# Two-layer hybrid backbone with attention, gated linear recurrence, and MLP

A Trainium2 kernel in Tile, and a series of changes to it. Each change is traced through the code, then its result is given.

The kernel runs two layers over 1,024 tokens (tiles 0 and 1 of 512 columns) and 256 context tokens (tile 2), with features on the partitions. Each layer projects Q, K, V and recurrence inputs from a modulated norm, runs four recurrence chunks, then full (branch a) and banded (branch b) attention, an output projection and an MLP; operands of the large matmuls are split into float32r high and low parts. Python generators emit the work, and `weave`, `chain`, `take` and `run` fix the order in which their steps enter the code. Tiles come from SBUF pools with tags "u" (48 slots), "c" (24, for tile 2), "p" (19), "raw", "hi" and "lo", and from PSUM tags "mm" (3), "sc" (4) and "pv" (1); Q, K and most features pass through the DRAM scratch tiles `qd`. Dependencies between engines are tracked per tile, weights follow the list `plan`, and a tile waits for a slot of its tag in the order of first writes.

## The inputs

The reference program's inputs, by name, type and shape:

~~~text
x: float32 [1, 1024, 1024]
c: float32 [1, 1024]
ctx: float32 [1, 256, 1024]
c_ctx: float32 [1024]
w_mod: float32 [2, 1024, 6144]
b_mod: float32 [2, 6144]
g_pre_mix: float32 [2, 1024]
g_post_mix: float32 [2, 1024]
g_pre_mlp: float32 [2, 1024]
g_post_mlp: float32 [2, 1024]
w_in: float32 [2, 1024, 2048]
g_q_a: float32 [2, 64]
g_k_a: float32 [2, 64]
sink_b: float32 [2, 4]
conv_w: float32 [2, 4, 512]
conv_b: float32 [2, 512]
lru_w_a: float32 [2, 2, 8, 64, 64]
lru_b_a: float32 [2, 2, 512]
lru_w_i: float32 [2, 2, 8, 64, 64]
lru_b_i: float32 [2, 2, 512]
lru_lambda: float32 [2, 2, 512]
w_out: float32 [2, 1024, 1024]
w_mlp_in: float32 [2, 1024, 4096]
w_mlp_out: float32 [2, 4096, 1024]
~~~

## The kernel

This version passes the check below.

~~~python
from contextlib import ExitStack
import numpy as np
import concourse.bass as bass
import concourse.tile as tile
from concourse import mybir
from concourse._compat import with_exitstack
F32 = mybir.dt.float32
F32R = mybir.dt.float32r
AF = mybir.ActivationFunctionType
ALU = mybir.AluOpType
AX = mybir.AxisListType
PSUM = bass.MemoryType.PSUM
DRAM = bass.MemoryType.DRAM
P = 128
DM = 1024
SEQ = 1024
CTX = 256
DEPTH = 2
KD = DM // P
DFF = 4096
NFF = DFF // P
GRID_W = 64
HD = 64
ROPE_BASE = 10000.0
EPS = 1e-6
NEG = -1e30
LN_HALF = float(np.log(0.5))
J = 6
QKC = ((2, "ka", True, 1), (6, "kb", False, 0), (0, "a0", True, 0), (1, "a1", True, 0),
       (4, "b0", False, 0), (5, "b1", False, 0))
XGR = (8, 9, 12, 10, 13, 11, 14, 15)
AHEAD = {"in": 2, "v": 2, "out": 2, "w1": 1, "w2": 1}
LO_DVE = ("in", "v")
SQ_POOL = (2, 5, 7)
PRE_POOL = (2, 4, 6)
TOK = (512, 512, 256)
CT = 2
XR0, GR0 = 8, 12
SHUF = [(i + 16) % 32 for i in range(32)]
@with_exitstack
def tile_hybrid_backbone(ctx: ExitStack, tc: tile.TileContext, x, ctxt, cc, w_mod, b_mod, gains,
                         w_in, w_v, gqk, sink, conv, lruw, lrub, lam, w_out, w1, w2,
                         cos, sin, bmask, ident, blk, sel, out):
    nc = tc.nc
    const = ctx.enter_context(tc.tile_pool(name="const", bufs=1))
    dram = ctx.enter_context(tc.tile_pool(name="scratch", bufs=1, space=DRAM))
    upool = ctx.enter_context(tc.tile_pool(name="u", bufs=48))
    cpool = ctx.enter_context(tc.tile_pool(name="c", bufs=24))
    ppool = ctx.enter_context(tc.tile_pool(name="p", bufs=19))
    rawp = ctx.enter_context(tc.tile_pool(name="raw", bufs=3))
    wsp = ctx.enter_context(tc.tile_pool(name="wsp", bufs=3))
    small = ctx.enter_context(tc.tile_pool(name="small", bufs=2))
    ps_mm = ctx.enter_context(tc.tile_pool(name="ps_mm", bufs=3, space=PSUM))
    ps_sc = ctx.enter_context(tc.tile_pool(name="ps_sc", bufs=4, space=PSUM))
    ps_pv = ctx.enter_context(tc.tile_pool(name="ps_pv", bufs=1, space=PSUM))
    vec = nc.vector
    gp = nc.gpsimd
    mm = nc.tensor.matmul
    nosync = mybir.DependencyInfo(mybir.DependencyClass.NoSync, mybir.DependencyReason.DATA)
    tset = {AF.Exp: "natural_log_exp_and_others", AF.Ln: "natural_log_exp_and_others",
            AF.Tanh: "gelu_apprx_tanh_and_others", AF.Gelu_apprx_tanh: "gelu_apprx_tanh_and_others"}
    win = {"set": None, "load": None, "ins": []}
    def act(out, in_, func, **kw):
        want = tset.get(func)
        if want is not None and want != win["set"]:
            ld = nc.scalar.preload_act_table_set(want)
            for i in win["ins"]:
                tc.add_manual_dep(ld.ins, i.name, nosync, reason="table set")
            win.update(set=want, load=ld.ins, ins=[])
        r = nc.scalar.activation(out, in_, func, **kw)
        if want is not None:
            tc.add_manual_dep(r.ins, win["load"].name, nosync, reason="table set")
            win["ins"].append(r.ins)
        return r
    def weave(*pairs):
        live = [[g, rate, 0.0] for g, rate in pairs]
        while live:
            it = min(live, key=lambda v: v[2])
            it[2] += 1.0 / it[1]
            try:
                next(it[0])
            except StopIteration:
                live.remove(it)
                continue
            yield
    def chain(*gens):
        for g in gens:
            yield from g
    def run(g):
        for _ in g:
            pass
    def f(ap):
        return ap.bitcast(F32)
    def utile(tt, dt=F32, name="ut"):
        if tt == CT:
            return cpool.tile([P, CTX], dt, tag="c", name=name + "c")
        return upool.tile([P, 512], dt, tag="u", name=name)
    def ptile(n=512, dt=F32, name="pt"):
        return ppool.tile([P, n], dt, tag="p", name=name)
    def mmtile(n=512, name="mmt"):
        return ps_mm.tile([P, n], F32, tag="mm", name=name)
    def sctile(n=512, name="sct"):
        return ps_sc.tile([P, n], F32, tag="sc", name=name)
    def load_const(src, shape, name):
        t = const.tile(shape, F32, name=name)
        nc.sync.dma_start(out=t, in_=src)
        return t
    cc_sb = load_const(cc, [P, KD, 2], "cc_sb")
    lam_sb = load_const(lam, [P, DEPTH * 2 * 4], "lam_sb")
    H, xt0, rs0 = {}, {}, {}
    def x_in(tt, k):
        if tt == CT:
            return ctxt[:, k, :]
        return x[:, k, 512 * tt:512 * tt + 512]
    def start_x(tt):
        xt0[tt] = [utile(tt, name="xt") for k in range(KD)]
        for k in range(KD):
            nc.sync.dma_start(out=xt0[tt][k], in_=x_in(tt, k))
    start_x(2)
    start_x(0)
    bm_sb = load_const(b_mod, [P, DEPTH, 48, 2], "bm_sb")
    g_sb = load_const(gains, [P, DEPTH, 4, KD], "g_sb")
    sel_sb = load_const(sel, [P, 2], "sel_sb")
    id_sb = load_const(ident, [P, P], "id_sb")
    blk_sb = load_const(blk, [P, P], "blk_sb")
    gqk_sb = load_const(gqk, [P, DEPTH, 2], "gqk_sb")
    sink_sb = load_const(sink, [P, DEPTH, 4], "sink_sb")
    conv_sb = load_const(conv, [P, DEPTH, 4, 5], "conv_sb")
    lrub_sb = load_const(lrub, [P, DEPTH, 2, 2, 4], "lrub_sb")
    mask_sb = load_const(bmask, [P, 384], "mask_sb")
    kc = const.tile([P, 3], F32, name="kc")
    vec.memset(kc[:, 0:1], EPS)
    vec.memset(kc[:, 1:2], 1e-37)
    vec.memset(kc[:, 2:3], LN_HALF)
    c_eps, c_tiny, c_half = kc[:, 0:1], kc[:, 1:2], kc[:, 2:3]
    mean_sb = const.tile([P, P], F32, name="mean_sb")
    vec.memset(mean_sb, 1.0 / DM)
    ones_sb = const.tile([P, HD], F32, name="ones_sb")
    vec.memset(ones_sb, 1.0)
    scol = const.tile([P, KD, 32], F32, name="scol")
    gp.memset(scol, 0.0)
    csig = const.tile([P, KD, 2], F32, name="csig")
    act(csig, cc_sb, AF.Tanh, scale=0.5)
    vec.scalar_tensor_tensor(csig, csig, 1.0, cc_sb, ALU.add, ALU.mult)
    vec.tensor_scalar(scol[:, :, 0:2], csig, 0.5, None, ALU.mult)
    nl = DEPTH * 8
    sp = const.tile([P, 6, nl], F32, name="sp")
    ab, th, e, z, z2, ser = (sp[:, i, :] for i in range(6))
    vec.tensor_scalar(ab, lam_sb, -1.0, None, ALU.mult)
    vec.tensor_tensor(ab, ab, lam_sb, ALU.max)
    act(th, ab, AF.Tanh, scale=1.0 / 32.0)
    vec.tensor_scalar(z, th, 1.0, None, ALU.add)
    vec.reciprocal(z, z)
    vec.tensor_scalar(e, th, -1.0, 1.0, ALU.mult, ALU.add)
    vec.tensor_tensor(e, e, z, ALU.mult)
    for _ in range(4):
        vec.tensor_tensor(e, e, e, ALU.mult)
    vec.tensor_scalar(z, e, 2.0, None, ALU.add)
    vec.reciprocal(z, z)
    vec.tensor_tensor(z, z, e, ALU.mult)
    vec.tensor_tensor(z2, z, z, ALU.mult)
    vec.memset(ser, 1.0 / 19.0)
    for n in range(17, 0, -2):
        vec.tensor_tensor(ser, ser, z2, ALU.mult)
        vec.tensor_scalar(ser, ser, 1.0 / n, None, ALU.add)
    vec.tensor_tensor(ser, ser, z, ALU.mult)
    vec.tensor_scalar(th, lam_sb, -1.0, 0.0, ALU.mult, ALU.max)
    nsp = const.tile([P, DEPTH, 2, 4], F32, name="nsp")
    vec.scalar_tensor_tensor(th, ser, 2.0, th, ALU.mult, ALU.add)
    vec.tensor_scalar(nsp.rearrange("p a b c -> p (a b c)"), th, -4.0, None, ALU.mult)
    def rstd_of(ps, n):
        l = ptile(n, name="rl")
        act(l, ps, AF.Ln, bias=c_eps)
        y0 = ptile(n, name="ry0")
        act(y0, l, AF.Exp, scale=-0.5)
        vec.scalar_tensor_tensor(l, ps, EPS, y0, ALU.add, ALU.mult)
        vec.scalar_tensor_tensor(l, l, -0.5, y0, ALU.mult, ALU.mult)
        vec.scalar_tensor_tensor(y0, l, 1.5, y0, ALU.add, ALU.mult)
        return y0
    def sum_squares(tiles, n, res):
        acc = [None, None]
        for k, t in enumerate(tiles):
            s = ptile(n, name="sq")
            act(s, t, AF.Square)
            i = 1 if k in SQ_POOL else 0
            if acc[i] is None:
                acc[i] = s
            else:
                (gp if i else vec).tensor_tensor(acc[i], acc[i], s, ALU.add)
            yield
        if acc[1] is not None:
            vec.tensor_tensor(acc[0], acc[0], acc[1], ALU.add)
        ps = mmtile(n, "ssq")
        mm(ps, mean_sb, acc[0], start=True, stop=True)
        res.append(rstd_of(ps, n))
        yield
    for tt in (2, 0):
        rs0[tt] = []
        run(sum_squares(xt0[tt], TOK[tt], rs0[tt]))
    lrubh = const.tile([P, DEPTH, 2, 2, 4], F32, name="lrubh")
    gp.tensor_scalar(lrubh, lrub_sb, 0.5, None, ALU.mult)
    sink8 = const.tile([P, DEPTH, 4], F32, name="sink8")
    gp.tensor_scalar(sink8, sink_sb, 8.0, None, ALU.mult)
    idr_sb = const.tile([P, P], F32R, name="idr_sb")
    vec.tensor_copy(idr_sb, id_sb)
    mc = const.tile([P, 4, P], F32R, name="mc")
    gp.memset(f(mc), 0.0)
    mods = [const.tile([P, 48, 2], F32, name=f"mods{l}") for l in range(DEPTH)]
    def mod_block(l, b, early=False):
        pg = mmtile(256, "pg")
        for hf in range(2):
            if early:
                raws = [upool.tile([P, 2, 256], F32, tag="u", name="rawe") for _ in range(2)]
                for i, r in enumerate(raws):
                    nc.sync.dma_start(out=r, in_=w_mod[l, b, hf, :, 2 * i:2 * i + 2, :])
                cols = [raws[k // 2][:, k % 2, :] for k in range(4)]
            else:
                raw = rawp.tile([P, 4, 256], F32, tag="raw", name="rawm")
                nc.sync.dma_start(out=raw, in_=w_mod[l, b, hf])
                cols = [raw[:, k, :] for k in range(4)]
            for k in range(4):
                mm(pg[32 * k:32 * k + 32, :], scol[:, 4 * hf + k, :], cols[k],
                   start=(hf == 0), stop=(hf == 1), skip_group_check=True)
        mod_finish()
        rs = small.tile([P, 256], F32, tag="rs", name="rs")
        act(rs, pg, AF.Copy)
        modp.append((l, b, rs))
    modp = []
    def mod_finish():
        while modp:
            l, b, rs = modp.pop()
            pt = mmtile(4, "ptm")
            for i in range(2):
                mm(pt[:, 2 * i:2 * i + 2], rs[:, P * i:P * i + P], sel_sb, start=True, stop=True,
                   skip_group_check=True)
            vec.tensor_tensor(mods[l][:, 2 * b:2 * b + 2, :], pt.rearrange("p (a b) -> p a b", a=2),
                              bm_sb[:, l, 2 * b:2 * b + 2, :], ALU.add)
    coef = [const.tile([P, 4, KD, 2], F32, name=f"coef{l}") for l in range(DEPTH)]
    def make_coef(l, j, k0=0, k1=KD):
        which, gi, plus = ((1, 0, 1.0), (2, 1, 0.0), (4, 2, 1.0), (5, 3, 0.0))[j]
        for s in range(2):
            vec.scalar_tensor_tensor(coef[l][:, j, k0:k1, s], mods[l][:, 8 * which + k0:8 * which + k1, s], plus,
                                     g_sb[:, l, gi, k0:k1], ALU.add, ALU.mult)
    def co(l, j, k, tt):
        s = 1 if tt == CT else 0
        return coef[l][:, j, k, s:s + 1]
    def shift(l, which, k, tt):
        s = 1 if tt == CT else 0
        return mods[l][:, 8 * which + k, s:s + 1]
    xs = [[dram.tile([P, TOK[tt]], F32, name=f"xs{tt}_{k}") for k in range(KD)] for tt in range(3)]
    plan = []
    for l in range(DEPTH):
        plan += [("in", l, c, 0) for c, *_ in QKC]
        plan += [("in", l, c, 0) for c in XGR]
        plan += [("v", l, 0, 0), ("v", l, 1, 0)]
        plan += [("in", l, c, 1) for c, *_ in QKC]
        plan += [("out", l, n, g) for g in range(2) for n in range(KD)]
        seq = list(range(NFF)) + list(range(J)) * (2 if l < DEPTH - 1 else 1)
        for i in range(len(seq) + 1):
            if i < len(seq):
                plan.append(("w1", l, seq[i], i))
            if i:
                plan.append(("w2", l, seq[i - 1], i - 1))
    wq = {"next": 0, "dma": None}
    wt = {}
    def issue_w():
        if wq["next"] >= len(plan):
            return
        kind, l, i, _ = key = plan[wq["next"]]
        wq["next"] += 1
        src = {"in": w_in, "v": w_v, "out": w_out, "w1": w1, "w2": w2}[kind][l, i]
        shape = [P, 4, 256] if kind == "v" else [P, KD, P]
        raw = rawp.tile(shape, F32, tag="raw", name="raw")
        wq["dma"] = nc.sync.dma_start(out=raw, in_=src).ins
        hi = wsp.tile(shape, F32R, tag="hi", name="whi")
        act(hi, raw, AF.Copy)
        lo = wsp.tile(shape, F32R, tag="lo", name="wlo")
        (vec if kind in LO_DVE else gp).tensor_tensor(lo, raw, f(hi), ALU.subtract)
        wt[key] = (hi, lo)
    def weight(*key):
        ahead = plan.index(key) + AHEAD[key[0]]
        while wq["next"] <= min(ahead, len(plan) - 1):
            issue_w()
        return wt.pop(key)
    def late(dma):
        if wq["dma"] is not None:
            tc.add_manual_dep(dma.ins, wq["dma"].name, nosync, reason="behind the weights")
    def dense(ps, w, xin):
        hi, lo = w
        n = len(xin)
        for k in range(n):
            xh, xl = xin[k]
            mm(ps, hi[:, k, :], xh, start=(k == 0), stop=False)
            mm(ps, hi[:, k, :], xl, start=False, stop=False)
            mm(ps, lo[:, k, :], xh, start=False, stop=(k == n - 1))
    def prenorm(l, j, which, tt, xt, dst, rstd=None):
        n = TOK[tt]
        if rstd is None:
            rstd = []
            yield from sum_squares(xt, n, rstd)
        rstd = rstd[0]
        h = dst[tt] = []
        for k in range(KD):
            hi = utile(tt, F32R, "hhi")
            lo = utile(tt, F32R, "hlo")
            if k in PRE_POOL:
                gp.tensor_tensor(xt[k], xt[k], rstd, ALU.mult)
                act(xt[k], xt[k], AF.Identity, scale=co(l, j, k, tt), bias=shift(l, which, k, tt))
                act(hi, xt[k], AF.Copy)
                gp.tensor_tensor(lo, xt[k], f(hi), ALU.subtract)
            else:
                vec.scalar_tensor_tensor(xt[k], xt[k], co(l, j, k, tt), rstd, ALU.mult, ALU.mult)
                act(hi, xt[k], AF.Identity, bias=shift(l, which, k, tt))
                vec.scalar_tensor_tensor(lo, xt[k], shift(l, which, k, tt), f(hi), ALU.add, ALU.subtract)
            h.append((hi, lo))
            yield
    def postnorm(l, j, tt, y, src, dst):
        n = TOK[tt]
        rstd = []
        yield from sum_squares(y, n, rstd)
        rstd = rstd[0]
        for k in range(KD):
            xr = ptile(n, name="xres")
            late(nc.sync.dma_start(out=xr, in_=src(tt, k)))
            gp.tensor_tensor(y[k], y[k], rstd, ALU.mult)
            vec.scalar_tensor_tensor(y[k], y[k], co(l, j, k, tt), xr, ALU.mult, ALU.add)
            if dst is not None:
                nc.sync.dma_start(out=dst(tt, k), in_=y[k])
            yield
    def x_scr(tt, k):
        return xs[tt][k]
    def x_out(tt, k):
        return out[:, k, 512 * tt:512 * tt + 512]
    pre0 = [prenorm(0, 0, 0, tt, xt0[tt], H, rs0[tt]) for tt in (2, 0)]
    for b in range(4):
        mod_block(0, b, early=True)
        mod_block(0, 4 + b, early=True)
        mod_finish()
        make_coef(0, 0, 2 * b, 2 * b + 2)
        for pg in pre0:
            next(pg)
            next(pg)
    for pg in pre0:
        run(pg)
    def first_chain():
        start_x(1)
        yield
        yield from prenorm(0, 0, 0, 1, xt0[1], H)
    chain_last = first_chain()
    for l in range(DEPTH):
        wc = l < DEPTH - 1
        order = (2, 0, 1)
        outs = order if wc else (0, 1)
        first = (0,)
        last = (2, 1) if wc else (1,)
        qd = {(nm, tt): dram.tile([P, TOK[tt]], F32, name=f"q{nm}_{l}_{tt}")
              for nm in ("a0", "a1", "ka", "b0", "b1", "kb", "f0", "f1", "f2", "f3", "f4", "f5", "f6", "f7") for tt in range(3)}
        modq = list(range(8, 24)) if l == 0 else []
        pend = []
        def flush(q):
            while q:
                q.pop(0)()
        def inproj(chunk, tts, evac, rnd=0):
            w = weight("in", l, chunk, rnd)
            for tt in tts:
                ps = mmtile(TOK[tt], "zin")
                dense(ps, w, H[tt])
                rest = evac(tt, ps)
                flush(pend)
                if rest is not None:
                    pend.append(rest)
                yield
            if modq:
                mod_block(0, modq.pop(0))
        XR, XC, HS, GR = {}, {}, {}, {}
        def lru(c):
            w = [conv_sb[:, l, c, j:j + 1] for j in range(4)]
            cb = conv_sb[:, l, c, 4:5]
            graw = ptile(name="graw").rearrange("p (g j) -> p g j", g=4)
            gp.memset(graw, 0.0)
            for b in range(2):
                late(nc.sync.dma_start(out=graw[64 * b:64 * b + 64, :, 64 * b:64 * b + 64], in_=lruw[l, c, b]))
            ghi = ptile(dt=F32R, name="ghi").rearrange("p (g j) -> p g j", g=4)
            act(ghi, graw, AF.Copy)
            glo = ptile(dt=F32R, name="glo").rearrange("p (g j) -> p g j", g=4)
            gp.tensor_tensor(glo, graw, f(ghi), ALU.subtract)
            xsplit = {}
            for tt in order:
                n = TOK[tt]
                xin = XR[c, tt]
                o = utile(tt, name="xc")
                vec.tensor_scalar(o, xin, w[2], cb, ALU.mult, ALU.add)
                vec.scalar_tensor_tensor(o[:, 2:n], xin[:, 0:n - 2], w[0], o[:, 2:n], ALU.mult, ALU.add)
                vec.scalar_tensor_tensor(o[:, 1:n], xin[:, 0:n - 1], w[1], o[:, 1:n], ALU.mult, ALU.add)
                vec.scalar_tensor_tensor(o[:, 0:n - 1], xin[:, 1:n], w[3], o[:, 0:n - 1], ALU.mult, ALU.add)
                if tt == 1:
                    p = XR[c, 0]
                    vec.scalar_tensor_tensor(o[:, 0:2], p[:, n - 2:n], w[0], o[:, 0:2], ALU.mult, ALU.add)
                    vec.scalar_tensor_tensor(o[:, 0:1], p[:, n - 1:n], w[1], o[:, 0:1], ALU.mult, ALU.add)
                if tt == 0:
                    p = XR[c, 1]
                    vec.scalar_tensor_tensor(o[:, n - 1:n], p[:, 0:1], w[3], o[:, n - 1:n], ALU.mult, ALU.add)
                XC[c, tt] = o
                xh = utile(tt, F32R, "xh")
                act(xh, o, AF.Copy)
                xl = utile(tt, F32R, "xl")
                gp.tensor_tensor(xl, o, f(xh), ALU.subtract)
                xsplit[tt] = (xh, xl)
                yield
            for d in range(2):
                tts = (2, 0, 1) if d == 0 else (2, 1, 0)
                sc = nsp[:, l, d, c:c + 1]
                st1 = {}
                for tt in tts:
                    n = TOK[tt]
                    xh, xl = xsplit[tt]
                    res = []
                    for gi in range(2):
                        ps = sctile(n, "gate")
                        g = 2 * d + gi
                        mm(ps, ghi[:, g, :], xh, start=True, stop=False)
                        mm(ps, ghi[:, g, :], xl, start=False, stop=False)
                        mm(ps, glo[:, g, :], xh, start=False, stop=True)
                        s = ptile(n, name=f"gate{gi}")
                        act(s, ps, AF.Tanh, scale=0.5, bias=lrubh[:, l, d, gi, c:c + 1])
                        res.append(s)
                    r, i = res
                    t = ptile(n, name="lt")
                    act(t, r, AF.Tanh, scale=sc, bias=sc)
                    vec.scalar_tensor_tensor(i, i, 1.0, XC[c, tt], ALU.add, ALU.mult)
                    st1[tt] = (r, i, t)
                    yield
                if d == 1:
                    for tt in outs:
                        act(GR[c, tt], GR[c, tt], AF.Gelu_apprx_tanh)
                    yield
                sq = {}
                for tt in tts:
                    a, u, t = st1[tt]
                    act(a, a, AF.Exp, scale=sc, bias=sc)
                    q = sq[tt] = ptile(TOK[tt], name="a2")
                    gp.tensor_tensor(q, a, a, ALU.mult)
                    vec.scalar_tensor_tensor(t, q, 1.0, t, ALU.add, ALU.mult)
                    yield
                st = 0.0
                for tt in tts:
                    n = TOK[tt]
                    a, u, t = st1[tt]
                    q = sq[tt]
                    act(t, t, AF.Ln, scale=-1.0, bias=c_tiny)
                    act(t, t, AF.Exp, scale=0.5, bias=c_half)
                    vec.tensor_tensor(u, u, t, ALU.mult)
                    if d == 0:
                        h = utile(tt, name="hs")
                        vec.tensor_tensor_scan(h, a, u, st, ALU.mult, ALU.add)
                        st = h[:, n - 1:n]
                        HS[c, tt] = h
                    else:
                        h = q
                        vec.tensor_tensor_scan(h[:, ::-1], a[:, ::-1], u[:, ::-1], st, ALU.mult, ALU.add)
                        st = h[:, 0:1]
                        if tt in outs:
                            hs = HS[c, tt]
                            gp.tensor_tensor(hs, hs, h, ALU.add)
                            gp.tensor_tensor(hs, hs, GR[c, tt], ALU.mult)
                            nc.sync.dma_start(out=qd[f"f{4 + c}", tt], in_=hs)
                    yield
        def qk_evac(nm, norm, gcol):
            def go(tt, ps):
                n = TOK[tt]
                zc = ptile(n, name="zc")
                act(zc, ps, AF.Copy)
                def rest():
                    if norm:
                        sq = ptile(n, name="zsq")
                        act(sq, zc, AF.Square)
                        pn = sctile(n, "zn")
                        mm(pn, blk_sb, sq, start=True, stop=True)
                        rstd = rstd_of(pn, n)
                        vec.scalar_tensor_tensor(zc, zc, gqk_sb[:, l, gcol:gcol + 1], rstd, ALU.mult, ALU.mult)
                    if tt != CT:
                        sh = ptile(n, name="zsh")
                        vec.stream_shuffle(sh, zc, SHUF)
                        tb = ptile(n, name="tcos")
                        late(nc.sync.dma_start(out=tb, in_=cos[:, 512 * tt:512 * tt + 512]))
                        gp.tensor_tensor(zc, zc, tb, ALU.mult)
                        tb = ptile(n, name="tsin")
                        late(nc.sync.dma_start(out=tb, in_=sin[:, 512 * tt:512 * tt + 512]))
                        gp.tensor_tensor(sh, sh, tb, ALU.mult)
                        vec.tensor_tensor(zc, zc, sh, ALU.add)
                    nc.sync.dma_start(out=qd[nm, tt], in_=zc)
                return rest
            return go
        def xr_evac(c):
            def go(tt, ps):
                t = utile(tt, name="xr")
                act(t, ps, AF.Copy)
                XR[c, tt] = t
            return go
        def gr_evac(c):
            def go(tt, ps):
                t = ptile(TOK[tt], name="gl")
                act(t, ps, AF.Copy)
                GR[c, tt] = t
            return go
        def qk_proj(tts, rnd, which):
            for i in which:
                chunk, nm, norm, gcol = QKC[i]
                yield from inproj(chunk, [t for t in tts if nm[0] == "k" or t in outs],
                                  qk_evac(nm, norm, gcol), rnd)
            flush(pend)
        def xg_proj(chunks):
            for c in chunks:
                if c < GR0:
                    yield from inproj(c, order, xr_evac(c - XR0))
                else:
                    yield from inproj(c, outs, gr_evac(c - GR0))
        V = {}
        def v_proj():
            wv = [weight("v", l, hf, 0) for hf in range(2)]
            for tt in order:
                for s in range(0, TOK[tt], 256):
                    vt = upool.tile([P, 2, 256], F32, tag="u", name="vt")
                    for i in range(2):
                        o = s + P * i
                        ps = mmtile(256, "vps")
                        for k in range(KD):
                            whi, wlo = wv[k // 4]
                            hh, hl = H[tt][k]
                            mm(ps, hh[:, o:o + P], whi[:, k % 4, :], start=(k == 0), stop=False)
                            mm(ps, hh[:, o:o + P], wlo[:, k % 4, :], start=False, stop=False)
                            mm(ps, hl[:, o:o + P], whi[:, k % 4, :], start=False, stop=(k == KD - 1))
                        act(vt[:, i, :], ps, AF.Copy)
                        V[tt, o // P] = vt[:, i, :]
                        yield
        feat = {tt: [None] * 8 for tt in outs}
        def split(tt, t, eng):
            hi = utile(tt, F32R, "fhi")
            act(hi, t, AF.Copy)
            lo = utile(tt, F32R, "flo")
            eng.tensor_tensor(lo, t, f(hi), ALU.subtract)
            return hi, lo
        KS = {}
        def kstacks(br):
            for tt in order:
                n = TOK[tt]
                kf = ptile(n, name="kf")
                nc.sync.dma_start(out=kf, in_=qd["k" + br, tt])
                for g in range(2):
                    own = slice(64 * g, 64 * g + 64)
                    oth = slice(64 - 64 * g, 128 - 64 * g)
                    kh = utile(tt, F32R, "kh")
                    kl = utile(tt, F32R, "kl")
                    vec.tensor_copy(kh[own], kf[own])
                    act(kh[oth], kf[own], AF.Copy)
                    vec.tensor_tensor(kl[0:64], kf[own], f(kh[own]), ALU.subtract)
                    gp.memset(f(kl[64:65]), -1.0)
                    KS[br, g, tt] = kh, kl
                    yield
        def attend_prep(tt, g, br, slot, res):
            n = TOK[tt]
            nq = n // P
            sinkd = br == "b"
            qf = ptile(n, name="qf")
            nc.sync.dma_start(out=qf, in_=qd[f"{br}{g}", tt])
            QS, QM = [], []
            for h in range(2):
                own = slice(64 * h, 64 * h + 64)
                oth = slice(64 - 64 * h, 128 - 64 * h)
                qs = utile(tt, F32R, "qs")
                qm = utile(tt, F32R, "qm")
                vec.tensor_copy(qs[own], qf[own])
                vec.tensor_tensor(qs[oth], qf[own], f(qs[own]), ALU.subtract)
                act(qm[0:64], qf[own], AF.Copy)
                QS.append(qs)
                QM.append(qm)
            yield
            local = sinkd and tt != CT
            ktiles = (CT,) if tt == CT else order
            nm = 2 if local else len(ktiles) + (1 if sinkd else 0)
            mx = small.tile([P, 2, 4, 4], F32, tag="mx", name="mx")
            for qc in range(nq):
                for h in range(2):
                    qcol = QS[h][:, P * qc:P * qc + P]
                    sk = sink8[:, l, 2 * g + h:2 * g + h + 1]
                    if local:
                        i = 4 * tt + qc
                        lo_b, hi_b = max(i - 1, 0), min(i + 2, 8)
                        w = P * (hi_b - lo_b)
                        ps = mmtile(w, "mxb")
                        b = lo_b
                        while b < hi_b:
                            kt = b // 4
                            e_ = min(hi_b, 4 * kt + 4)
                            mm(ps[:, P * (b - lo_b):P * (e_ - lo_b)], qcol,
                               KS[br, g, kt][0][:, P * (b - 4 * kt):P * (e_ - 4 * kt)],
                               start=(b == lo_b), stop=(e_ == hi_b), skip_group_check=True)
                            b = e_
                        jk = ptile(w, name="jk")
                        m0 = P * (lo_b - (i - 1))
                        vec.tensor_tensor_reduce(jk, ps, mask_sb[:, m0:m0 + w], 1.0, sk, ALU.add,
                                                 ALU.max, mx[:, h, qc, 0:1])
                        ps = mmtile(CTX, "mxc")
                        mm(ps, qcol, KS[br, g, CT][0], start=True, stop=True)
                        vec.tensor_reduce(mx[:, h, qc, 1:2], ps, AX.X, ALU.max)
                    else:
                        for j, kt in enumerate(ktiles):
                            ps = mmtile(TOK[kt], "mxa")
                            mm(ps, qcol, KS[br, g, kt][0], start=True, stop=True)
                            vec.tensor_reduce(mx[:, h, qc, j:j + 1], ps, AX.X, ALU.max)
                        if sinkd:
                            vec.tensor_copy(mx[:, h, qc, nm - 1:nm], sk)
                yield
            for h in range(2):
                o = 64 * slot + 32 * h
                vec.tensor_reduce(mc[:, 0:nq, o:o + 1].rearrange("p a b -> p (a b)"),
                                  mx[:, h, 0:nq, 0:nm], AX.X, ALU.max)
            pm = mmtile(n, "pm")
            for qc in range(nq):
                mm(pm[:, P * qc:P * qc + P], mc[:, qc, :], idr_sb, start=True, stop=True,
                   skip_group_check=True)
            for h in range(2):
                o = 64 * slot + 32 * h
                act(QM[h][64:65, :], pm[o:o + 1, :], AF.Copy)
            res.append((QS, QM))
            yield
        def attend_units(tt, g, br, res, spill):
            QS, QM = res[0]
            n = TOK[tt]
            sinkd = br == "b"
            local = sinkd and tt != CT
            units = [(CT, 0, 0, n), (CT, 1, 0, n)]
            if tt != CT:
                for b in range(8):
                    if br == "a":
                        units.append((b // 4, b % 4, 0, n))
                    else:
                        q0 = max(b - 1, 4 * tt)
                        q1 = min(b + 2, 4 * tt + 4)
                        if q0 < q1:
                            units.append((b // 4, b % 4, P * (q0 - 4 * tt), P * (q1 - 4 * tt)))
            pv = ps_pv.tile([P, n], F32, tag="pv", name="pv")
            pacc = [None, None]
            prob = {}
            def scores(ui):
                kt, j, q0, q1 = units[ui]
                w = q1 - q0
                kh, kl = KS[br, g, kt]
                for h in range(2):
                    ps = sctile(w, "sc")
                    mm(ps, kh[:, P * j:P * j + P], QS[h][:, q0:q1], start=True, stop=False)
                    mm(ps, kl[0:65, P * j:P * j + P], QM[h][0:65, q0:q1], start=False, stop=True)
                    pt = ptile(w, name="prob")
                    act(pt, ps, AF.Exp, scale=0.125)
                    if local and kt != CT:
                        b = 4 * kt + j
                        for qb, step in ((b - 1, 1), (b + 1, -1)):
                            o = P * (qb - 4 * tt) - q0
                            if 0 <= o < w:
                                gp.affine_select(pt[:, o:o + P], pt[:, o:o + P], pattern=[[step, P]],
                                                 compare_op=ALU.is_ge, fill=0.0, base=0,
                                                 channel_multiplier=-step)
                    prob[ui, h] = pt
            def values(ui):
                kt, j, q0, q1 = units[ui]
                vcol = (0 if br == "a" else P) + HD * g
                for h in range(2):
                    pt = prob.pop((ui, h))
                    mm(pv[64 * h:64 * h + 64, q0:q1], V[kt, j][:, vcol:vcol + HD], pt,
                       start=(ui == 0), stop=(ui == len(units) - 1), skip_group_check=True)
                    if ui == 0:
                        pacc[h] = pt
                    else:
                        (gp if h == 0 else vec).tensor_tensor(pacc[h][:, q0:q1], pacc[h][:, q0:q1], pt,
                                                              ALU.add)
            scores(0)
            yield
            for ui in range(len(units)):
                if ui + 1 < len(units):
                    scores(ui + 1)
                if ui == 1:
                    flush(afin)
                values(ui)
                yield
            flush(afin)
            pvs = ptile(n, name="pvs")
            act(pvs, pv, AF.Copy)
            def finish():
                if sinkd:
                    for h in range(2):
                        ex = ptile(n, name="ex")
                        act(ex[0:1, :], f(QM[h][64:65, :]), AF.Exp, scale=-0.125,
                            bias=sink_sb[64:65, l, 2 * g + h:2 * g + h + 1])
                        vec.tensor_tensor(pacc[h][0:1, :], pacc[h][0:1, :], ex[0:1, :], ALU.add)
                den = mmtile(n, "den")
                for h in range(2):
                    mm(den[64 * h:64 * h + 64, :], ones_sb, pacc[h], start=True, stop=True,
                       skip_group_check=True)
                lg = ptile(n, name="lg")
                act(lg, den, AF.Ln)
                act(lg, lg, AF.Exp, scale=-1.0)
                w_ = ptile(n, name="w_")
                vec.scalar_tensor_tensor(w_, den, -1.0, lg, ALU.mult, ALU.mult)
                vec.scalar_tensor_tensor(lg, w_, 2.0, lg, ALU.add, ALU.mult)
                vec.tensor_tensor(pvs, pvs, lg, ALU.mult)
                fi = (0 if br == "a" else 2) + g
                if spill:
                    nc.sync.dma_start(out=qd[f"f{fi}", tt], in_=pvs)
                else:
                    feat[tt][fi] = split(tt, pvs, vec)
            afin.append(finish)
        afin = []
        preps = {}
        slots = {}
        def prep_gen(job):
            slots[job] = len(slots) % 2
            preps[job] = []
            yield from attend_prep(*job, slots[job], preps[job])
        def attention(jobs, nxt=None, keep=()):
            for i, job in enumerate(jobs):
                if job not in preps:
                    yield from prep_gen(job)
                follow = jobs[i + 1] if i + 1 < len(jobs) else nxt
                u = attend_units(*job, preps[job], job not in keep)
                if follow is not None:
                    yield from weave((u, 2), (prep_gen(follow), 1))
                else:
                    yield from u
            if nxt is None:
                flush(afin)
        H2 = {}
        def out_proj(grp, gi):
            for tt in grp:
                for c in (4, 5, 6, 7, 0, 1, 2, 3):
                    if feat[tt][c] is None:
                        t = ptile(TOK[tt], name="fc")
                        nc.sync.dma_start(out=t, in_=qd[f"f{c}", tt])
                        feat[tt][c] = split(tt, t, gp if c % 2 else vec)
                        yield
            Y[gi] = {tt: [] for tt in grp}
            for nchunk in range(KD):
                w = weight("out", l, nchunk, gi)
                for tt in grp:
                    ps = mmtile(TOK[tt], "yps")
                    dense(ps, w, feat[tt])
                    y = utile(tt, name="y")
                    act(y, ps, AF.Copy)
                    Y[gi][tt].append(y)
                    yield
        def mid_chain(grp, gi):
            for tt in grp:
                src = x_in if l == 0 else x_scr
                yield from postnorm(l, 1, tt, Y[gi][tt], src, x_scr)
                yield from prenorm(l, 2, 3, tt, Y[gi][tt], H2)
        Y = {}
        run(weave((qk_proj((2, 0), 0, range(6)), 1), (chain_last, 2)))
        run(xg_proj(XGR[0:3]))
        for c in range(3):
            run(weave((lru(c), 3), (xg_proj(XGR[3 + 2 * c:5 + 2 * c]), 1)))
        jf = [(tt, g, br) for br in "ab" for tt in outs if tt != 1 for g in range(2)]
        jl = [(1, g, br) for br in "ba" for g in range(2)]
        def tail_proj():
            yield from v_proj()
            yield from qk_proj((1,), 1, (0, 1))
            yield from kstacks("a")
        run(weave((lru(3), 2), (tail_proj(), 1)))
        def b_proj():
            yield from kstacks("b")
            yield from qk_proj((1,), 1, range(2, 6))
        run(weave((attention(jf, jl[0]), 3), (b_proj(), 1)))
        while modq:
            mod_block(0, modq.pop(0))
        mod_finish()
        if l == 0:
            for j in range(1, 4):
                make_coef(0, j)
        def last_part():
            yield from weave((attention(jl[:2], jl[2]), 1), (kstacks("a"), 1))
            yield from attention(jl[2:], None, jl[-1:])
            yield from out_proj(last, 1)
        run(weave((last_part(), 1), (chain(out_proj(first, 0), mid_chain(first, 0)), 1)))
        chain_mid = mid_chain(last, 1)
        ACC = {tt: [None] * KD for tt in outs}
        modq1 = list(range(24)) if l == 0 else []
        def mlp1(tt, w):
            n = TOK[tt]
            ps = mmtile(n, "m1")
            dense(ps, w, H2[tt])
            r = ptile(n, name="relu")
            act(r, ps, AF.Relu)
            gp.tensor_tensor(r, r, r, ALU.mult)
            hi = ptile(n, F32R, "h1hi")
            act(hi, r, AF.Copy)
            lo = ptile(n, F32R, "h1lo")
            vec.tensor_tensor(lo, r, f(hi), ALU.subtract)
            return hi, lo
        def mlp2(tt, h1, w):
            n = TOK[tt]
            for nchunk in range(KD):
                ps = sctile(n, "m2")
                wh = w[0][:, nchunk, :]
                mm(ps, wh, h1[0], start=True, stop=False)
                mm(ps, wh, h1[1], start=False, stop=False)
                mm(ps, w[1][:, nchunk, :], h1[0], start=False, stop=True)
                if ACC[tt][nchunk] is None:
                    a = utile(tt, name="acc")
                    act(a, ps, AF.Copy)
                    ACC[tt][nchunk] = a
                else:
                    a = ACC[tt][nchunk]
                    vec.tensor_tensor(a, a, ps, ALU.add)
        Hn = {}
        def end_chain(tts, l=l, wc=wc, ACC=ACC, Hn=Hn):
            for tt in tts:
                yield from postnorm(l, 3, tt, ACC[tt], x_scr, x_scr if wc else x_out)
                if wc:
                    yield from prenorm(l + 1, 0, 0, tt, ACC[tt], Hn)
        allt = first + last
        steps = [(j, j, 0, True) for j in range(J)]
        steps += [(j, j, tt, tt == allt[0]) for j in range(J, NFF) for tt in allt]
        nfirst = len(steps)
        for i, tt in enumerate(last):
            steps += [(j, NFF + J * i + j, tt, True) for j in range(J)]
        def mlp():
            W1, W2 = None, None
            done = None
            for i in range(len(steps) + 1):
                if i < len(steps):
                    j, idx, tt, fresh = steps[i]
                    if fresh:
                        W1 = weight("w1", l, j, idx)
                    h1 = mlp1(tt, W1)
                if done is not None:
                    pj, pidx, ptt, pfresh, ph1 = done
                    if pfresh:
                        W2 = weight("w2", l, pj, pidx)
                    mlp2(ptt, ph1, W2)
                    if modq1 and pfresh:
                        mod_block(1, modq1.pop(0))
                        if not modq1:
                            mod_finish()
                            for jj in range(4):
                                make_coef(1, jj)
                yield i
                if i < len(steps):
                    done = (j, idx, tt, fresh, h1)
        g = mlp()
        npre = J
        def take(gen, count):
            for _ in range(count):
                try:
                    next(gen)
                except StopIteration:
                    return
                yield
        run(weave((take(g, npre), 1), (chain_mid, 6)))
        run(take(g, nfirst + 1 - npre))
        side = end_chain(first)
        for tt in last[:-1]:
            run(weave((take(g, J), 1), (side, 6)))
            side = end_chain((tt,))
        run(weave((g, 1), (side, 6)))
        chain_last = end_chain(last[-1:])
        if not wc:
            run(chain_last)
        H = Hn
def _pack(inp):
    A = np.ascontiguousarray
    def feat_major(a):
        return A(a.T.reshape(KD, P, -1).transpose(1, 0, 2))
    def vec_cols(a):
        return a.reshape(DEPTH, -1, P).transpose(2, 0, 1)
    o = {}
    o["x"] = feat_major(inp["x"][0])
    o["ctxt"] = feat_major(inp["ctx"][0])
    cc = np.stack([inp["c"][0], inp["c_ctx"]], axis=-1)
    o["cc"] = A(cc.reshape(KD, P, 2).transpose(1, 0, 2))
    wm = inp["w_mod"].reshape(DEPTH, 2, 4, P, 24, 256)
    o["w_mod"] = A(wm.transpose(0, 4, 1, 3, 2, 5))
    o["b_mod"] = A(np.repeat(vec_cols(inp["b_mod"])[..., None], 2, axis=-1))
    g = np.stack([inp[k] for k in ("g_pre_mix", "g_post_mix", "g_pre_mlp", "g_post_mlp")], axis=1)
    o["gains"] = A(g.reshape(DEPTH, 4, KD, P).transpose(3, 0, 1, 2))
    wi = inp["w_in"].reshape(DEPTH, KD, P, 16, P)
    o["w_in"] = A(wi.transpose(0, 3, 2, 1, 4))
    wv = wi[:, :, :, [3, 7], :].reshape(DEPTH, 2, 4, P, 256)
    o["w_v"] = A(wv.transpose(0, 1, 3, 2, 4))
    gq = np.stack([inp["g_q_a"], inp["g_k_a"]], axis=1)
    o["gqk"] = A(np.concatenate([gq, gq], axis=2).transpose(2, 0, 1))
    o["sink"] = A(np.broadcast_to(inp["sink_b"][None], (P, DEPTH, 4)))
    cw = np.concatenate([inp["conv_w"], inp["conv_b"][:, None]], axis=1)
    o["conv"] = A(cw.reshape(DEPTH, 5, 4, P).transpose(3, 0, 2, 1))
    lw = np.stack([inp["lru_w_a"], inp["lru_w_i"]], axis=2)
    lw = lw.reshape(DEPTH, 2, 2, 4, 2, HD, HD)
    o["lruw"] = A(lw.transpose(0, 3, 4, 5, 1, 2, 6).reshape(DEPTH, 4, 2, HD, 4, HD))
    lb = np.stack([inp["lru_b_a"], inp["lru_b_i"]], axis=2)
    o["lrub"] = A(lb.reshape(DEPTH, 2, 2, 4, P).transpose(4, 0, 1, 2, 3))
    o["lam"] = A(inp["lru_lambda"].reshape(DEPTH, 2, 4, P).transpose(3, 0, 1, 2).reshape(P, -1))
    wo = inp["w_out"].reshape(DEPTH, KD, P, KD, P)
    o["w_out"] = A(wo.transpose(0, 3, 2, 1, 4))
    w1 = inp["w_mlp_in"].reshape(DEPTH, KD, P, NFF, P)
    o["w1"] = A(w1.transpose(0, 3, 2, 1, 4))
    o["w2"] = A(inp["w_mlp_out"].reshape(DEPTH, NFF, P, KD, P))
    return o
def _tables():
    f4 = np.float32
    half = HD // 2
    inv = f4(ROPE_BASE) ** (-np.arange(0, half, 2, dtype=f4) / f4(half))
    t = np.arange(SEQ)
    row = (t // GRID_W).astype(f4)
    col = (t % GRID_W).astype(f4)
    d = np.arange(P) % HD
    ang = np.where((d < half)[:, None], row[None, :], col[None, :]) * inv[d % 16][:, None]
    ang = ang.astype(f4)
    sign = np.where(d % 32 < 16, -1.0, 1.0).astype(f4)[:, None]
    q = np.arange(P)[:, None]
    k = np.arange(384)[None, :]
    o = {}
    o["cos"] = np.cos(ang).astype(f4)
    o["sin"] = (np.sin(ang) * sign).astype(f4)
    o["bmask"] = np.where(np.abs(q + P - k) <= P, 0.0, NEG).astype(f4)
    o["ident"] = np.eye(P, dtype=f4)
    o["blk"] = (np.kron(np.eye(2), np.ones((HD, HD))) / HD).astype(f4)
    sel = np.zeros((P, 2), f4)
    for j in range(4):
        sel[32 * j, 0] = 1.0
        sel[32 * j + 1, 1] = 1.0
    o["sel"] = sel
    return o
_ORDER = ["x", "ctxt", "cc", "w_mod", "b_mod", "gains", "w_in", "w_v", "gqk", "sink", "conv", "lruw",
          "lrub", "lam", "w_out", "w1", "w2", "cos", "sin", "bmask", "ident", "blk", "sel"]
def kernel(**inputs):
    import concourse.bacc as bacc
    from concourse.bass_utils import run_bass_kernel_spmd
    arrs = {**_pack({k: np.asarray(v) for k, v in inputs.items()}), **_tables()}
    nc = bacc.Bacc("TRN2", target_bir_lowering=False, num_devices=1)
    feeds, args = {}, []
    for name in _ORDER:
        a = arrs[name]
        feeds[f"in_{name}"] = a
        args.append(nc.dram_tensor(f"in_{name}", a.shape, F32, kind="ExternalInput").ap())
    o = nc.dram_tensor("out_0", (P, KD, SEQ), F32, kind="ExternalOutput").ap()
    with tile.TileContext(nc, schedule_with_timeline_sim=True) as tc:
        tile_hybrid_backbone(tc, *args, o)
    r = run_bass_kernel_spmd(nc, [feeds], core_ids=[0])
    y = r.results[0]["out_0"]
    return np.ascontiguousarray(y.transpose(1, 0, 2).reshape(DM, SEQ).T)[None]
~~~

## The check

Each version is built for the chip and then run in the instruction-level simulator with its race detector on. The run must end, and the outputs must be finite and agree with the reference within bounds. A version can fail by a data race (a PSUM bank conflict among them), a semaphore race, a deadlock, NaN or inf, wrong values, a read of memory that it has not written, or a refusal by the build. The simulator fills memory that was never written with NaN and refuses most reads of bytes that still belong to an earlier tile. Tile gives a tile its slot at its first write; tiles of one tag take their slots in the order in which the code first writes them, while other ready work may be reordered; a deadlock over slots is found when the kernel is built.

## Change 1, to the kernel above

~~~diff
--- before.py
+++ after.py
@@ -766,7 +766,7 @@
         run(weave((lru(3), 2), (tail_proj(), 1)))
         def b_proj():
             yield from kstacks("b")
-            yield from qk_proj((1,), 1, range(2, 6))
+            yield from qk_proj(last, 1, range(2, 6))
         run(weave((attention(jf, jl[0]), 3), (b_proj(), 1)))
         while modq:
             mod_block(0, modq.pop(0))
~~~

The change passes `last` in place of `(1,)` to the `qk_proj` call of `b_proj`, and `last` is `(2, 1)` in layer 0. Two things are to be checked: whether tag "c" has slots for `H[2]`, the `KS` tiles and the `qs`/`qm` tiles live during `attention(jf, jl[0])`, and whether each read of `qd["a0", 2]` and its siblings gets complete, correct values.

In layer 0 `H[2]` is 8 `hhi` and 8 `hlo` tiles, 16 of the 24 slots of tag "c". `dense(ps, w, H[tt])` in `b_proj` now reads them for chunks 0, 1, 4 and 5, so they stay live until then. `kstacks("a")` holds 4 slots for tile 2, and job `(2, 0, "a")` takes the last 4 for `qs` and `qm`. Once its scores are through, those 4 go to the tile-2 `kh` and `kl` of `kstacks("b")`, next in order: 16 + 4 + 4 = 24.

Then `qs` of job `(2, 1, "a")` waits. Without it the job's "mxa" tiles of tag "mm" cannot be written, and every later "mm" tile stands behind them. The "zin" tiles of `b_proj` come later, after its six `kstacks` steps, so `dense` never lets go of `H[2]`. The `KS` tiles wait for this job and for later jobs, whose "mm" tiles queue behind too. The circle is closed.

The second projection would write the same product of `H[2]` that round 0 already wrote whole, so the values in `qd` hold. The slots deadlock.

Verdict: it deadlocks.

Result: the version deadlocked.

~~~text
DeadlockException: Deadlock detected!
Tile whi_3836 (needed by I-3837, InstActivation from kernel.py::70) is waiting for a slot of tag 'hi' of pool 'wsp' (bufs=3); all of that tag's slots are held by whi_3230, whi_3289, whi_3675.
Tile raw_5241 (needed by I-5242, InstDMACopy from kernel.py::274) is waiting for a slot of tag 'raw' (without tag= or offset=, a tile's tag is its name) of pool 'raw' (bufs=3); all of that tag's slots are held by raw_3834, raw_4021, raw_4168.
[cut]
~~~

## Change 2, to the kernel above

~~~diff
--- before.py
+++ after.py
@@ -187,13 +187,13 @@
                 acc[i] = s
             else:
                 (gp if i else vec).tensor_tensor(acc[i], acc[i], s, ALU.add)
-            yield
+            yield n / 800
         if acc[1] is not None:
             vec.tensor_tensor(acc[0], acc[0], acc[1], ALU.add)
         ps = mmtile(n, "ssq")
         mm(ps, mean_sb, acc[0], start=True, stop=True)
         res.append(rstd_of(ps, n))
-        yield
+        yield n / 170
     for tt in (2, 0):
         rs0[tt] = []
         run(sum_squares(xt0[tt], TOK[tt], rs0[tt]))
@@ -313,7 +313,7 @@
                 act(hi, xt[k], AF.Identity, bias=shift(l, which, k, tt))
                 vec.scalar_tensor_tensor(lo, xt[k], shift(l, which, k, tt), f(hi), ALU.add, ALU.subtract)
             h.append((hi, lo))
-            yield
+            yield n / 400
     def postnorm(l, j, tt, y, src, dst):
         n = TOK[tt]
         rstd = []
@@ -326,7 +326,7 @@
             vec.scalar_tensor_tensor(y[k], y[k], co(l, j, k, tt), xr, ALU.mult, ALU.add)
             if dst is not None:
                 nc.sync.dma_start(out=dst(tt, k), in_=y[k])
-            yield
+            yield n / 400
     def x_scr(tt, k):
         return xs[tt][k]
     def x_out(tt, k):
@@ -344,7 +344,7 @@
         run(pg)
     def first_chain():
         start_x(1)
-        yield
+        yield 0.1
         yield from prenorm(0, 0, 0, 1, xt0[1], H)
     chain_last = first_chain()
     for l in range(DEPTH):
@@ -369,7 +369,7 @@
                 flush(pend)
                 if rest is not None:
                     pend.append(rest)
-                yield
+                yield TOK[tt] / 100
             if modq:
                 mod_block(0, modq.pop(0))
         XR, XC, HS, GR = {}, {}, {}, {}
@@ -406,7 +406,7 @@
                 xl = utile(tt, F32R, "xl")
                 gp.tensor_tensor(xl, o, f(xh), ALU.subtract)
                 xsplit[tt] = (xh, xl)
-                yield
+                yield TOK[tt] / 180
             for d in range(2):
                 tts = (2, 0, 1) if d == 0 else (2, 1, 0)
                 sc = nsp[:, l, d, c:c + 1]
@@ -429,7 +429,7 @@
                     act(t, r, AF.Tanh, scale=sc, bias=sc)
                     vec.scalar_tensor_tensor(i, i, 1.0, XC[c, tt], ALU.add, ALU.mult)
                     st1[tt] = (r, i, t)
-                    yield
+                    yield TOK[tt] / 280
                 if d == 1:
                     for tt in outs:
                         act(GR[c, tt], GR[c, tt], AF.Gelu_apprx_tanh)
@@ -556,7 +556,7 @@
                     vec.tensor_tensor(kl[0:64], kf[own], f(kh[own]), ALU.subtract)
                     gp.memset(f(kl[64:65]), -1.0)
                     KS[br, g, tt] = kh, kl
-                    yield
+                    yield TOK[tt] / 400
         def attend_prep(tt, g, br, slot, res):
             n = TOK[tt]
             nq = n // P
@@ -574,7 +574,7 @@
                 act(qm[0:64], qf[own], AF.Copy)
                 QS.append(qs)
                 QM.append(qm)
-            yield
+            yield 2.5
             local = sinkd and tt != CT
             ktiles = (CT,) if tt == CT else order
             nm = 2 if local else len(ktiles) + (1 if sinkd else 0)
@@ -600,6 +600,7 @@
                         m0 = P * (lo_b - (i - 1))
                         vec.tensor_tensor_reduce(jk, ps, mask_sb[:, m0:m0 + w], 1.0, sk, ALU.add,
                                                  ALU.max, mx[:, h, qc, 0:1])
+                        yield w / 640
                         ps = mmtile(CTX, "mxc")
                         mm(ps, qcol, KS[br, g, CT][0], start=True, stop=True)
                         vec.tensor_reduce(mx[:, h, qc, 1:2], ps, AX.X, ALU.max)
~~~

The change gives many `yield` statements a number and adds one `yield` between the "mxb" and "mxc" steps of `attend_prep`. Two things are to be checked: whether the added `yield` leaves an order of first writes in which every tag, "mm" and "u" included, finds slots, and whether `weave`, `chain`, `take` and `run` advance their generators correctly when numbers are yielded.

The added `yield` follows `vec.tensor_tensor_reduce`, the only reader of "mxb". Every "mm" tile ("mxa", "mxb", "mxc", "pm", "den", "zin", "yps" and the others) is written and read within one generator step, so none stays open across it. Only preps of branch b on tiles 0 and 1 lengthen, from 6 yields to 14, and `qs` and `qm` are still taken in the first step.

During `jf`, tag "u" needs at most `KS` 16, V 5, `H[1]` 16, q tiles 8 and 2 pending `qm`: 47. In the weave of `last_part` with `out_proj`, at the seventh `y`, live tiles are `KS` 14, V 5, q 8, `feat` 16 and `y` 7: 50. The sixth and seventh `y` wait, keeping two "mm" slots. The units of `(1, 0, "b")`, still two steps per prep step, then emit `scores(5)` and `scores(6)`, which take only "sc" and "p" tiles and end 2 `qs` and 2 `KS` tiles: 46. Later `feat[0]` is gone and demand stays within 40 for the rest of that weave.

`weave` and `take` call `next` and ignore its value, `run` discards it, and `chain` passes it on. Numbers steer nothing.

Verdict: it passes the check.

Result: the version passed the check.

## Change 3, to the kernel above

~~~diff
--- before.py
+++ after.py
@@ -556,7 +556,7 @@
                     vec.tensor_tensor(kl[0:64], kf[own], f(kh[own]), ALU.subtract)
                     gp.memset(f(kl[64:65]), -1.0)
                     KS[br, g, tt] = kh, kl
-                    yield
+                    yield TOK[tt] / 400
         def attend_prep(tt, g, br, slot, res):
             n = TOK[tt]
             nq = n // P
@@ -574,7 +574,7 @@
                 act(qm[0:64], qf[own], AF.Copy)
                 QS.append(qs)
                 QM.append(qm)
-            yield
+            yield 2.5
             local = sinkd and tt != CT
             ktiles = (CT,) if tt == CT else order
             nm = 2 if local else len(ktiles) + (1 if sinkd else 0)
@@ -587,7 +587,7 @@
                         i = 4 * tt + qc
                         lo_b, hi_b = max(i - 1, 0), min(i + 2, 8)
                         w = P * (hi_b - lo_b)
-                        ps = mmtile(w, "mxb")
+                        ps = sctile(w, "mxb")
                         b = lo_b
                         while b < hi_b:
                             kt = b // 4
@@ -600,17 +600,19 @@
                         m0 = P * (lo_b - (i - 1))
                         vec.tensor_tensor_reduce(jk, ps, mask_sb[:, m0:m0 + w], 1.0, sk, ALU.add,
                                                  ALU.max, mx[:, h, qc, 0:1])
-                        ps = mmtile(CTX, "mxc")
+                        yield w / 640
+                        ps = sctile(CTX, "mxc")
                         mm(ps, qcol, KS[br, g, CT][0], start=True, stop=True)
                         vec.tensor_reduce(mx[:, h, qc, 1:2], ps, AX.X, ALU.max)
+                        yield 0.4
                     else:
                         for j, kt in enumerate(ktiles):
-                            ps = mmtile(TOK[kt], "mxa")
+                            ps = sctile(TOK[kt], "mxa")
                             mm(ps, qcol, KS[br, g, kt][0], start=True, stop=True)
                             vec.tensor_reduce(mx[:, h, qc, j:j + 1], ps, AX.X, ALU.max)
+                            yield TOK[kt] / 720
                         if sinkd:
                             vec.tensor_copy(mx[:, h, qc, nm - 1:nm], sk)
-                yield
             for h in range(2):
                 o = 64 * slot + 32 * h
                 vec.tensor_reduce(mc[:, 0:nq, o:o + 1].rearrange("p a b -> p (a b)"),
@@ -623,7 +625,7 @@
                 o = 64 * slot + 32 * h
                 act(QM[h][64:65, :], pm[o:o + 1, :], AF.Copy)
             res.append((QS, QM))
-            yield
+            yield 1.5
         def attend_units(tt, g, br, res, spill):
             QS, QM = res[0]
             n = TOK[tt]
~~~

The change moves the row-maximum scores of `attend_prep` from `mmtile` to `sctile`, gives some `yield` statements numbers, and yields after each score tile instead of each `qc`. Two things are to be checked: whether the four slots of tag "sc" serve `attend_prep` and `scores` together without a deadlock, and whether tag "u" still finds slots under the new interleaving of `last_part` with `out_proj` and `mid_chain`.

Each score tile of `attend_prep` is now an "sc" tile whose matmuls and one `vec` reduction stand before the next `yield`. `scores` writes two "sc" tiles, and `act(pt, ps, AF.Exp, scale=0.125)` reads each in the same step. The `QM` row that `scores` needs comes from `pm`, still tag "mm", in the last step of that job's own prep, which `attention` exhausts before the job's `attend_units` starts. No "sc" tile waits for anything emitted after its step, so four slots serve both users.

`qs` and `qm` are still taken in the first prep step. `weave` counts yields only, so the units of `(1, 0, "b")` run two steps per prep step. At the seventh `y` of `out_proj`, tag "u" has `KS` 14, V 5, q 8, `feat` 16 and `y` 7: 50 for 48 slots. Two `y` wait, while `scores(5)` and `scores(6)`, on "sc" and "p" alone, end 2 `qs` and 2 `KS` tiles: 46.

The longer preps, 18 and 26 yields, let `mid_chain` run ahead. By then `feat[0]` is released, and demand stays within 40 for the rest of that weave.

Verdict: it passes the check.

Result: the version passed the check.
